# A change to a kernel

A Trainium2 kernel in raw Bass. Each change is traced through the code before it is run; then its result is given, and at the end why.

## The inputs

From the reference program:

~~~python
D_MODEL = 1024
BATCH = 1
SEQ = 512
DEPTH = 2
DEC_BATCH = 8
DEC_SEQ = 8
PAST_LEN = 4096
PAGE_SIZE = 128
N_AB = (DEPTH + 1) // 2
N_C = DEPTH // 2
D_A = D_MODEL // 2
POOL_WINDOWS = (2, 4, 8, 16)
N_POOL_GROUPS = len(POOL_WINDOWS)
POOL_GROUP = D_A // N_POOL_GROUPS
POOL_BUF = max(POOL_WINDOWS) - 1
D_B = D_MODEL // 2
CONV_K = 31
CONV_BUF = CONV_K - 1
D_C = D_MODEL
H_C = 8
CHUNK = 128
D_FF = 2816
FFN_K = 3
FFN_BUF = FFN_K - 1
EPS = 1e-6
kernel_name = "pool_conv_sgu_hybrid_step"
_drawn_inputs = setup_inputs
def setup_inputs(seed: int = 0) -> dict:
    key = jax.random.key(seed)
    ks = jax.random.split(key, 32)
    f32 = jnp.float32
    def nrm(k, shape, scale):
        return jax.random.normal(k, shape, f32) * scale
    return {
        "x_prompt": nrm(ks[0], (BATCH, SEQ, D_MODEL), 1.0),
        "x_sample": nrm(ks[1], (DEC_BATCH, DEC_SEQ, D_MODEL), 1.0),
        "state_pool": nrm(ks[2], (N_AB, DEC_BATCH, POOL_BUF, D_A), 1.0),
        "state_conv": nrm(ks[3], (N_AB, DEC_BATCH, CONV_BUF, D_B), 0.5),
        "state_ffn": nrm(ks[4], (DEPTH, DEC_BATCH, FFN_BUF, 2 * D_FF), 1.0),
        "mix_norm": 1.0 + nrm(ks[5], (DEPTH, D_MODEL), 0.02),
        "w_in_ab": nrm(ks[6], (N_AB, D_MODEL, D_A + 2 * D_B), D_MODEL ** -0.5),
        "pool_w": nrm(ks[7], (N_AB, N_POOL_GROUPS, POOL_GROUP, POOL_GROUP), POOL_GROUP ** -0.5),
        "pool_scale": 0.5 + nrm(ks[8], (N_AB, D_A), 0.05),
        "conv_w": nrm(ks[9], (N_AB, CONV_K, D_B), CONV_K ** -0.5),
        "conv_b": nrm(ks[10], (N_AB, D_B), 0.02),
        "conv_norm_g": 1.0 + nrm(ks[11], (N_AB, D_B), 0.02),
        "conv_norm_b": nrm(ks[12], (N_AB, D_B), 0.02),
        "w_out_ab": nrm(ks[13], (N_AB, D_A + D_B, D_MODEL), (D_A + D_B) ** -0.5),
        "w_in_c": nrm(ks[14], (N_C, D_MODEL, 2 * D_C), D_MODEL ** -0.5),
        "sgu_norm_g": 1.0 + nrm(ks[15], (N_C, D_C), 0.02),
        "sgu_norm_b": nrm(ks[16], (N_C, D_C), 0.02),
        "sgu_w": nrm(ks[17], (N_C, H_C, CHUNK, CHUNK), 0.5 * CHUNK ** -0.5),
        "sgu_bias": 1.0 + nrm(ks[18], (N_C, H_C, CHUNK), 0.1),
        "w_out_c": nrm(ks[19], (N_C, D_C, D_MODEL), D_C ** -0.5),
        "ffn_norm": 1.0 + nrm(ks[20], (DEPTH, D_MODEL), 0.02),
        "w_up": nrm(ks[21], (DEPTH, D_MODEL, 2 * D_FF), D_MODEL ** -0.5),
        "ffn_conv_w": nrm(ks[22], (DEPTH, FFN_K, 2 * D_FF), FFN_K ** -0.5),
        "ffn_conv_b": nrm(ks[23], (DEPTH, 2 * D_FF), 0.02),
        "w_down": nrm(ks[24], (DEPTH, D_FF, D_MODEL), D_FF ** -0.5),
        "final_norm": 1.0 + nrm(ks[25], (D_MODEL,), 0.02),
    }
def setup_inputs(seed=0):
    import zlib
    import numpy as np
    out = dict(_drawn_inputs(seed))
    spreads = {}
    factors = {'conv_b': 3.019,
     'conv_norm_g': 5.11,
     'conv_norm_b': 6.106,
     'sgu_norm_g': 23.207,
     'sgu_norm_b': 23.243,
     'ffn_conv_b': 3.2,
     'final_norm': 22.058,
     'pool_scale': 4.872,
     'ffn_norm': 2.768,
     'sgu_bias': 3.212}
    for name, (base, spread) in spreads.items():
        noise = np.random.default_rng([zlib.crc32(name.encode()), seed]).standard_normal(out[name].shape)
        drawn = base * np.exp(spread * noise) if base else spread * noise
        out[name] = __import__('jax').numpy.asarray(drawn.astype(out[name].dtype))
    for name, factor in factors.items():
        out[name] = (out[name] * factor).astype(out[name].dtype)
    return out
~~~

## The kernel

This version passes the check below. Parts that the changes do not touch are left out, as marked.

~~~python
from contextlib import ExitStack
import concourse.bass as bass
from concourse import mybir
F32 = mybir.dt.float32
F32R = mybir.dt.float32r
ALU = mybir.AluOpType
ACT = mybir.ActivationFunctionType
P = 128
PSUM_BANK = 512
WINDOWS = (2, 4, 8, 16)
def hybrid_trunk(nc, x, params, w_in_ab, pool_w, w_out_ab, w_in_c, w_out_c, w_up, w_down, gate_w, gate_bias,
                 gate_w_samples, pool_state, conv_state, ffn_state, state_pool, state_conv, y_prompt, y_sample,
                 pool_prompt, pool_old, pool_new, conv_prompt, conv_old, conv_new, sgu_v_prompt, sgu_v_sample,
                 ffn_rows):
    _, PR, D = y_prompt.shape
    NS, DS, _ = y_sample.shape
    SM = NS * DS
    T = PR + SM
    HALF = T // 2
    KD = D // P
    DH = D // 2
    KH = DH // P
    KF = w_down.shape[3] // P
    GROUPS = ((0, 8), (8, 8), (16, KF - 16))
    PB = state_pool.shape[2]
    CB = state_conv.shape[2]
    TAPS = CB + 1
    PE_TAPS = 10
    V_TAPS = TAPS - PE_TAPS
    FB = ffn_state.shape[3] // NS
    FK = FB + 1
    CH = PR // P
    EPS = 1e-6
    RT = CH + 1
# ... lines 35 to 39 left out
    AT = {pk: n for n, pk in enumerate(ORDER)}
    BANK = (0, 1, 2, 3, 0, 2, 4, 5, 6, 7, 0, 2, 4, 5, 1, 6, 7, 0, 2, 3, 4, 5, 1, 7, 6, 4, 2, 3)
    HALF_OF = [n % 8 for n in range(24)] + [4, 5, 6, 7]
# ... lines 43 to 66 left out
    RAW = {}
    RAW_SLOT, RAW_COUNT, RAW_FREES = [], [], []
    def raw_tile(slot, frees, unit=None):
# ... lines 70 to 76 left out
    for layer in range(2):
# ... lines 78 to 91 left out
    for c, u in enumerate(PAIR_UNIT):
# ... lines 93 to 96 left out
    def tiles_of(u):
        if U_OUT0 <= u < U_FFN0:
            return KH
        for f in U_FFN:
            for b, (_, n), fast in zip(U_GROUP, GROUPS, FAST):
                if not fast and f + b + 2 * n <= u < f + b + 2 * n + KD:
                    return n
        return KD
# ... lines 105 to 110 stand in the diff
        PC[name] = at
        at += n
    NP0 = PC["conv_w"]
    NPAR = at
    GL = CB + PR + NS * (CB + DS)
    XL = PB + PR + NS * (PB + DS)
    UL = FB + PR + NS * (FB + DS)
    BK = T - HALF + NS * FB
    HB = PR - HALF
    yp_rows = y_prompt.rearrange("b (r p) d -> p (b r) d", p=P)
    ys_rows = y_sample.rearrange("s t d -> (s t) d")
    with ExitStack() as ctx:
        def sb(name, shape, dt=F32):
            return ctx.enter_context(nc.sbuf_tensor(name, shape, dt))
        def sem(name):
            return ctx.enter_context(nc.semaphore(name))
        ctx.enter_context(nc.allow_non_contiguous_dma(reason="small state rows"))
        X = sb("residual", [P, KD, T])
        xh = sb("x_hi", [P, KD, T], F32R)
        xl = sb("x_lo", [P, KD, T], F32R)
        w_raw = [sb(f"w_raw{s}", [P, KD * P]) for s in range(2)]
        w_hi = [sb(f"w_hi{s}", [P, KD * P], F32R) for s in range(4)]
        w_lo = [sb(f"w_lo{s}", [P, KD * P], F32R) for s in range(4)]
        par = sb("params", [P, NPAR])
        state_T = sb("ffn_state_T", [P, 2, 2 * KF, NS * FB])
        ident = sb("ident", [P, P])
        ones = sb("ones", [P, P])
        rstd = sb("rstd", [P, T])
        sq = sb("squares", [P, 2, T])
        sqacc = sb("squares_sum", [P, T])
        poolw = sb("pool_w_sb", [P, KH, P])
        eps = sb("eps", [P, 1])
        table = sb("table", [P, 8])
        std = sb("std", [P, RT])
        rinv = sb("rinv", [P, RT])
# ... lines 146 to 148 left out
        at = -(-nc.sbuf_base // 32) * 32
# ... lines 150 to 153 left out
        hh, hl = placed("h_hi", 0, KD, T), placed("h_lo", KD * T, KD, T)
# ... lines 155 to 178 left out
        new_x = sqacc[:, 0:KH * SM].rearrange("p (a b) -> p a b", a=KH)
        new_glu = sqacc[:, KH * SM:2 * KH * SM].rearrange("p (a b) -> p a b", a=KH)
# ... lines 181 to 184 left out
        stash = cut(F1, (FB + NS * FB), 2 * KF)
        F2 = F1 + (FB + NS * FB) * 2 * KF
        back_raw = cut(F2, KD // 2, HALF)
        F3 = F2 + KD // 2 * HALF
        raw_more = cut(F3, 2, KD * P)
        F4 = F3 + 2 * KD * P
# ... lines 191 to 196 stand in the diff
            at = up[:, j, k:k + 1]
            return bass.AP(at.tensor, at.offset, [[HIDDEN + ARENA, P], [HALF, 2], [1, BK]])
        V = cut(0, KD, T)
        U = cut(KD * T, KD, T)
        v_rows = [cut(F3 + i * RT * P, RT, P) for i in range(2)]
        rstd_v = cut(F3 + 2 * RT * P, T)
        gate_w_T = cut(F4, KD, P)
        gate_b = cut(F4 + KD * P, KD, P)
        block_w = cut(F2, KD, SM)[0:SM]
        PS = ctx.enter_context(nc.psum_tensor("psum", [P, 8, PSUM_BANK], F32))
        acc = lambda slot: PS[:, 2 * slot:2 * slot + 2, 0:HALF]
        S0, S1, M0, M1 = 4, 5, 6, 7
# ... lines 209 to 213 left out
        raws = [w_raw[0][:, :], w_raw[1][:, :], raw_more[:, 0, :], raw_more[:, 1, :]]
# ... lines 215 to 218 left out
        raw_ready = [sem(f"raw_ready{q}") for q in range(4)]
        hi_ready, lo_ready, unit_done, acc_free = sem("w_hi_ready"), sem("w_lo_ready"), sem("unit_done"), sem("acc_free")
# ... lines 221 to 223 left out
        sq_ready, sq_added = sem("sq_ready"), sem("sq_added")
        var_mm, std_ready, rinv_ready, diag_ready = sem("var_mm"), sem("std_ready"), sem("rinv_ready"), sem("diag_ready")
        bc_mm, rstd_ready = sem("bc_mm"), sem("rstd_ready")
# ... lines 227 to 231 left out
        wx_ready, win_step, d_ready = sem("window_x_ready"), sem("win_step"), sem("d_ready")
        pool_scale_ready = sem("pool_scale_ready")
        pool_mm, hh_ready, h_lo_ready = sem("pool_mm"), sem("hh_ready"), sem("h_lo_ready")
        ya_read, ya_hi, ya_ready = sem("ya_read"), sem("ya_hi"), sem("ya_ready")
        mean_mm, cent_ready = sem("mean_mm"), sem("cent_ready")
        csq_ready, csq_added = sem("csq_ready"), sem("csq_added")
        cn_ready, cs_ready = sem("cn_ready"), sem("cs_ready")
        st_out = sem("st_out")
        tap0_ready, tap1_ready, tap_ready = sem("tap0_ready"), sem("tap1_ready"), sem("tap_ready")
        blk_hi, blk_sum, blk_step, blk_ready = sem("block_hi"), sem("block_sum"), sem("block_step"), sem("block_ready")
        w_sum_pool, w_sum = sem("w_sum_pool"), sem("w_sum")
        p1_ready, m_step = sem("p1_ready"), sem("m_step")
        silu_ready, h_ready, pad_ready, stash_ready = sem("silu_ready"), sem("h_ready"), sem("pad_ready"), sem("stash_ready")
        st_ffn, gw_ready = sem("st_ffn"), sem("gate_w_ready")
        vsum = sem("vsum")
        vsq_ready, vsq_added = sem("vsq_ready"), sem("vsq_added")
# ... lines 248 to 254 stand in the diff
        def pcol(name, i):
            if isinstance(i, int):
                return par[:, PC[name] + i:PC[name] + i + 1]
            return par[:, bass.ds(i + PC[name], 1)]
        @block.sync
        def _(sp):
            def load(r, src):
                slot = RAW_SLOT[r]
                earlier = [q for q in range(r) if RAW_SLOT[q] == slot]
                if earlier:
                    sp.wait_ge(lo_ready, RAW_FREES[earlier[-1]])
                sp.dma_start(raws[slot][:, 0:src.shape[1]], src).then_inc(raw_ready[slot], 16)
            for k in range(KD):
                sp.dma_start(X[:, k, :], x[:, k, :]).then_inc(ld_x[k], 16)
# ... lines 269 to 283 left out
            for layer in range(2):
# ... lines 285 to 289 left out
                for (t0, n), rb in zip(GROUPS, R_GROUP):
                    r0 = R_FFN[layer] + rb
                    for t in range(2 * n):
                        if rb == 0 and t == 2 and layer == 0:
                            sp.wait_ge(conv_whole, KH)
                            sp.wait_ge(conv_samples, KH)
                            sp.wait_ge(st_out, 16 * 4)
                        if rb == 0 and t == 2 and layer == 1:
                            sp.wait_ge(vn_ready, KD)
                            sp.wait_ge(z_mm, KD)
                            sp.wait_ge(st_v[0], 16 * KD)
                            sp.wait_ge(st_v[1], 16 * KD)
# ... lines 302 to 313 stand in the diff
            sp.wait_ge(st_v[0], 16 * KD)
            sp.wait_ge(st_v[1], 16 * KD)
            sp.wait_ge(st_y, 16 * RT)
        @block.tensor
        def _(pe):
            def products(q, k, r_at, nk, rh, rl, first, final, slot=None, lo=None):
                for n, (w, r) in enumerate(((w_hi, rh), (w_hi, rl), (w_lo, rh))):
                    if n == 2 and lo is not None:
                        pe.wait_ge(lo_ready, lo + 1)
                    for half in range(2):
                        last = nc.tensor.matmul(PS[:, 2 * (q % 2 if slot is None else slot) + half, 0:HALF], w[q][:, k * P:(k + 1) * P],
# ... lines 325 to 327 left out
            def weights(u, free=None):
                pe.wait_ge(lo_ready, u + 1)
# ... lines 330 to 333 left out
            def unit(q, u, nk, rh, rl, ready=None, base=0, middle=None, r0=0, order=None, free=None):
                weights(u, free)
                order = order or range(nk)
                for at, k in enumerate(order):
                    if ready is not None:
                        pe.wait_ge(ready, base + at + 1)
                    last = products(q, k, r0 + k, nk, rh, rl, at == 0, at == nk - 1)
                    if middle is not None and at == nk // 2:
                        middle()
                last.then_inc(unit_done, 1)
            def two_units(u, nk, rh, rl, ready, base):
                for q in range(2):
                    weights(u + q)
                    for k in range(nk - 1):
                        if q == 0:
                            pe.wait_ge(ready, base + k + 1)
                        products((u + q) % 4, k, k, nk, rh, rl, k == 0, False)
# ... lines 351 to 361 stand in the diff
                pe.wait_ge(diag_ready, r + 1)
                nc.tensor.matmul(PS[:, M0, 0:PR], ones[:, :], diag[:, 0:CH, :], start=True, stop=True)
                nc.tensor.matmul(PS[:, M1, 0:SM], ones[:, :], diag[:, CH, P - SM:P], start=True, stop=True)\
                    .then_inc(bc_mm, 1)
            def norm_sums(n, r, bank=S0, at=0):
                pe.wait_ge(sq_added, (KD - 1) * (n + 1))
                if n == 0:
                    pe.wait_ge(const_ready, 1)
                row_sums(sqacc, bank=bank, at=at).then_inc(var_mm, 1)
            def first_products(q, k):
                if k == 0:
                    pe.wait_ge(hi_ready, q + 1)
                pe.wait_ge(xl_ready, k + 1)
                last = products(q, k, k, KD, xh, xl, k == 0, k == KD - 1, lo=q if k == 0 else None)
                if k == KD - 1:
                    last.then_inc(unit_done, 1)
            def third_unit():
                pe.wait_ge(lo_ready, U_IN0 + 3)
                for k in range(KD):
# ... lines 381 to 384 left out
                    last = products(2, k, k, KD, xh, xl, k == 0, k == KD - 1, 2)
# ... lines 386 to 393 left out
            def conv_taps(c):
# ... lines 395 to 399 left out
                for n in range(PE_TAPS):
                    k = V_TAPS + n
                    pe.wait_ge(tap_w_ready, PE_TAPS * c + n + 1)
                    last = nc.tensor.matmul(PS[:, S0, 0:PR], tap_w[:, n, :], glu[:, c, k:k + PR],
# ... lines 404 to 416 left out
            def conv_mean(c):
                for half in range(2):
                    last = nc.tensor.matmul(PS[:, M0 + half, 0:HALF], ones[:, :],
# ... lines 420 to 446 left out
            for c in range(KH):
                last = conv_mean(c)
# ... lines 449 to 466 left out
            def block_products(ud, nk, blocks):
                half_of_hidden = {1: B11, 5: T1, 2: B21, 3: B22, 6: T2, 7: T3, 4: T4}
                for n, (p, kind) in enumerate(ORDER):
# ... lines 470 to 481 left out
                    for k in range(nk):
                        if block not in (B11, T1):
                            pe.wait_ge(blk_ready, blocks + 2 * nk + 5 * k + block - 1)
                        for a, (ws, rs) in enumerate(((w_hi, bh), (w_hi, bl), (w_lo, bh))):
                            last = nc.tensor.matmul(PS[:, BANK[n], 0:HALF], ws[w][:, cols + k * P:cols + (k + 1) * P],
# ... lines 487 to 489 left out
            def ffn(layer):
                n = 2 * layer + 1
                r = (2, 5)[layer]
                for g, ((t0, nt), ub) in enumerate(zip(GROUPS, U_GROUP)):
                    u0 = U_FFN[layer] + ub
                    ud = u0 + 2 * nt
                    if g == 0:
                        unit(0, u0, KD, xh, xl, xl_ready, KD * n)
                        norm_sums(n, r)
                        def middle():
# ... lines 500 to 502 left out
                        unit(1, u0 + 1, KD, xh, xl, middle=middle)
                    else:
                        unit(0, u0, KD, xh, xl, free=u0 - MS + FREED_AT[AT[3, 5]] + 1)
                        unit(1, u0 + 1, KD, xh, xl)
                    unit(2, u0 + 2, KD, xh, xl)
                    unit(3, u0 + 3, KD, xh, xl)
                    plain_units(u0 + 4, KD, xh, xl, 2 * nt - 4)
# ... lines 510 to 528 stand in the diff
            def middle1():
                spread(3)
            unit(1, U_IN1 + 1, KD, xh, xl, middle=middle1)
            unit(2, U_IN1 + 2, KD, xh, xl)
            unit(3, U_IN1 + 3, KD, xh, xl)
            plain_units(U_IN1 + 4, KD, xh, xl, KD - 4)
            def v_turn(m):
# ... lines 536 to 542 left out
                nc.tensor.transpose(PS[0:SM, M1, 0:P], V[:, m, PR:T], ident[:, :]).then_inc(v_T, 1)
# ... lines 544 to 555 left out
            def v_mean():
                pe.wait_ge(vsum, KD - 1)
                for half in range(2):
                    last = nc.tensor.matmul(PS[:, S0 + half, 0:HALF], ones[:, :],
# ... lines 560 to 571 left out
            unit(0, uu, KD, xh, xl, middle=v_mean)
            unit(1, uu + 1, KD, xh, xl)
            unit(2, uu + 2, KD, xh, xl, middle=v_var)
            spread(4)
            for m in range(3, KD):
                unit(m % 4, uu + m, KD, xh, xl, middle=lambda: turn_and_gate(2 * (m - 3)))
                if m < KD - 1:
                    turn_and_gate(2 * (m - 3) + 1)
            two_units(U_OUT1, KD, hh, hl, h_lo_ready, H_MIX[1])
            unit(2, U_OUT1 + 2, KD, hh, hl)
            unit(3, U_OUT1 + 3, KD, hh, hl)
            plain_units(U_OUT1 + 4, KD, hh, hl, KD - 4)
# ... lines 584 to 597 stand in the diff
            def split_n(u, done=None):
                if u >= N_UNITS:
                    return
                slot, nk, raw = u % 4, tiles_of(u), RAW[u]
                act.wait_ge(raw_ready[RAW_SLOT[raw]], RAW_COUNT[raw] * 16)
                if u >= 4:
                    act.wait_ge(unit_done, u - 3 if done is None else done)
                nc.scalar.activation(w_hi[slot][:, 0:nk * P], raws[RAW_SLOT[raw]][:, 0:nk * P], ACT.Copy).then_inc(hi_ready, 1)
            def norm_in(n, m, r, gname, gi):
                gain_hi(n, m, gname, gi)
                square(n, m, r)
            def gain_hi(n, m, gname, gi):
                act.wait_ge(*((ld_x[m], 16) if n == 0 else (acc_free, X_FINAL[n] + m + 1)))
                nc.scalar.activation(xh[:, m, :], X[:, m, :], ACT.Identity, bias=0.0,
                                     scale=pcol(gname, gi)).then_inc(xh_ready, 1)
            def square(n, m, r):
                if m == 0:
                    if r:
                        act.wait_ge(var_mm, r)
                        act.wait_ge(bc_mm, r)
                    if n == 1:
                        act.wait_ge(st_out, 16 * 4)
                elif m >= 3:
                    act.wait_ge(sq_added, (KD - 1) * n + m - 2)
                if n == 0 and m == 0:
                    nc.scalar.activation(PS[:, M0:M1 + 1, 0:HALF], halves(X[:, m, :]), ACT.Square).then_inc(sq_ready, 1)
                    return
                dst = sqacc[:, :] if m == 0 else sq[:, m % 2, :]
                nc.scalar.activation(dst, X[:, m, :], ACT.Square).then_inc(sq_ready, 1)
            def root(r, width, bank=S0, at=0):
                act.wait_ge(var_mm, r + 1)
                nc.scalar.activation(std[:, :], PS[:, bank, at:at + RT], ACT.Sqrt, bias=eps[:, 0:1],
                                     scale=1.0 / width).then_inc(std_ready, 1)
# ... lines 631 to 647 left out
            for c in range(KH):
                last = nc.scalar.activation(smp(xa[:, c, PB + PR:XL], PB + DS)[:, :, 0:PB], smp(pool_rows[:, c, :], PB),
# ... lines 650 to 652 left out
            for c in range(KH):
                last = nc.scalar.activation(smp(glu[:, c, CB + PR:GL], CB + DS)[:, :, 0:CB], smp(conv_rows[:, c, :], CB),
# ... lines 655 to 660 left out
            def diagonals(c):
# ... lines 662 to 666 left out
                for n in range(PE_TAPS):
                    nc.scalar.activation(tap_w[:, n, :], ident[:, :], ACT.Copy,
                                         scale=pcol("conv_w", (TAPS - PE_TAPS + n) * KH + c)).then_inc(tap_w_ready, 1)
# ... lines 670 to 785 left out
            def ffn(layer):
                n = 2 * layer + 1
                r = (2, 5)[layer]
                for g, ((t0, nt), ub) in enumerate(zip(GROUPS, U_GROUP)):
# ... lines 790 to 828 left out
                    for i in range(nt):
                        for j in range(2):
# ... lines 831 to 842 left out
                            nc.scalar.activation(conv_acc(j), window(j, 0), ACT.Identity,
                                                 bias=pcol("ffn_conv_b", ti + layer * 2 * KF),
                                                 scale=pcol("ffn_conv_w", ti + layer * FK * 2 * KF)).then_inc(tap0_ready, 1)
# ... lines 846 to 848 left out
                    if FAST[g]:
# ... lines 850 to 852 left out
                        def second_copy():
                            act.wait_ge(tap_ready, (nt + c0) * 2)
                            copy_p1(ud, 1)
                        blocks_hi(nt - 1, second_copy)
                        for m in range(8, MS):
                            if m in (AT[2, 1] + 8, AT[3, 1] + 4):
                                copy_p1(ud, 2 if m < 24 else 3)
                            block_hi(layer, g, m)
                        for q, m in enumerate((18, 20, 26)):
                            split_n(ud + MS + q, ud + m)
# ... lines 863 to 873 stand in the diff
                                act.dma_start(block_w, gate_w_samples).then_inc(ld_gw, 16)
# ... lines 875 to 895 stand in the diff
                if m == 0:
                    act.wait_ge(bc_mm, 4)
                    act.wait_ge(var_mm, 4)
                elif m >= 3:
                    act.wait_ge(vsq_added, m - 2)
                dst = sqacc[:, :] if m == 0 else sq[:, m % 2, :]
                nc.scalar.activation(dst, V[:, m, :], ACT.Square).then_inc(vsq_ready, 1)
            split_n(U_IN1 + 3)
            root(3, D)
            take_rstd(3, rstd)
            split_n(U_IN1 + 4)
            for m in range(2, KD):
                split_n(U_IN1 + m + 3)
            def v_affine(m):
                act.wait_ge(vn_ready, m + 1)
                nc.scalar.activation(V[:, m, :], V[:, m, :], ACT.Identity, bias=pcol("sgu_norm_b", m),
                                     scale=pcol("sgu_norm_g", m)).then_inc(va_ready, 1)
# ... lines 913 to 943 left out
            for m in range(1, KD):
                if m % 2:
                    split_n(uu + 7 + m // 2)
# ... lines 947 to 949 left out
            uz_hi(KD - 2)
            uz_hi(KD - 1)
            for m in range(KD):
# ... lines 953 to 967 stand in the diff
            pool.wait_ge(const_ready, 1)
            nc.gpsimd.affine_select(out=ident[:, :], in_=ones[:, :], compare_op=ALU.is_equal, fill=0.0, base=0,
                                    pattern=[[-1, P]], channel_multiplier=1).then_inc(ident_ready, 1)
            nc.gpsimd.memset(eps[:, :], EPS).then_inc(const_ready, 1)
            at = 0
            for w in WINDOWS:
                for j in range(w - 1):
                    nc.gpsimd.memset(corr[:, at:at + 1], w / (j + 1)).then_inc(corr_ready, 1)
                    at += 1
            def split_n(u):
                if u >= N_UNITS:
                    return
                slot, nk = u % 4, tiles_of(u)
                pool.wait_ge(hi_ready, u + 1)
                nc.gpsimd.tensor_tensor(w_lo[slot][:, 0:nk * P], raws[RAW_SLOT[RAW[u]]][:, 0:nk * P],
                                        w_hi[slot][:, 0:nk * P].bitcast(F32), ALU.subtract).then_inc(lo_ready, 1)
# ... lines 984 to 988 left out
            def windows(n):
# ... lines 990 to 997 left out
                src, lo, width = xa[:, g, :], 0, 1
                for level in range(g + 1):
# ... lines 1000 to 1005 left out
                    src, width = dst, 2 * width
# ... lines 1007 to 1051 left out
            def block_sum(layer, g, p, kind):
# ... lines 1053 to 1057 left out
                first, second = raws[RAW_SLOT[r]], raws[RAW_SLOT[r + 1]]
# ... lines 1059 to 1075 left out
            def ffn(layer):
                for g, ((t0, nt), ub) in enumerate(zip(GROUPS, U_GROUP)):
# ... lines 1078 to 1097 left out
                    for i in range(nt):
                        for j in range(2):
# ... lines 1100 to 1109 left out
                            pool.wait_ge(acc_free, u + 1)
                            dst = stash[:, :, ti]
                            nc.gpsimd.tensor_copy(dst[:, 0:FB], up[:, j, PR:PR + FB]).then_inc(stash_ready, 1)
                            nc.gpsimd.tensor_copy(dst[:, FB:].rearrange("p (s r) -> p s r", r=FB),
                                                  smp(up[:, j, FB + PR:UL], FB + DS)[:, :, DS:DS + FB]).then_inc(stash_ready, 1)
                    if FAST[g]:
                        for m in range(5, MS):
                            block_lo(layer, g, m)
                            if m == AT[0, 7]:
                                block_sum(layer, g, 1, 6)
# ... lines 1120 to 1127 stand in the diff
                if m == 2:
                    pool.wait_ge(ld_gw, 32)
                    nc.gpsimd.affine_select(out=gate_w_T, in_=gate_w_T, compare_op=ALU.is_ge, fill=0.0, base=0,
                                            pattern=[[0, KD], [1, P]], channel_multiplier=-1).then_inc(gw_ready, 1)
                    nc.gpsimd.affine_select(out=block_w, in_=block_w, compare_op=ALU.is_ge, fill=0.0, base=0,
                                            pattern=[[0, KD], [1, SM]], channel_multiplier=-1).then_inc(gw_ready, 1)
                if m == 1:
                    pool.wait_ge(acc_free, U_IN1 + 2)
                    pool.wait_ge(bc_mm, 4)
                    nc.gpsimd.tensor_tensor(sq[:, 0, :], V[:, 0, :], V[:, 1, :], ALU.add).then_inc(vsum, 1)
                elif m > 1:
                    pool.wait_ge(acc_free, U_IN1 + m + 1)
                    pool.wait_ge(vsum, m - 1)
                    nc.gpsimd.tensor_tensor(sq[:, 0, :], sq[:, 0, :], V[:, m, :], ALU.add).then_inc(vsum, 1)
            uu = U_IN1 + KD
            for m in range(2 * KD):
                split_n(uu + m + 3)
            pool.wait_ge(xl_ready, 4 * KD)
            pool.wait_ge(st_v[0], 16 * KD)
            pool.wait_ge(st_v[1], 16 * KD)
            pool.wait_ge(z_mm, KD)
# ... lines 1149 to 1154 stand in the diff
                dve.wait_ge(xh_ready, KD * n + m + 1)
                nc.vector.scalar_tensor_tensor(out=xl[:, m, :], in0=X[:, m, :], scalar=pcol(gname, gi),
                                               in1=xh[:, m, :].bitcast(F32), op0=ALU.mult, op1=ALU.subtract)\
                    .then_inc(xl_ready, 1)
            def add_square(n, m):
                dve.wait_ge(sq_ready, KD * n + m + 1)
                if m > 1:
                    dve.wait_ge(sq_added, (KD - 1) * n + m - 1)
                nc.vector.tensor_tensor(sqacc[:, :], sqacc[:, :], sq[:, m % 2, :], ALU.add).then_inc(sq_added, 1)
            def residual(u, m):
                dve.wait_ge(unit_done, u + 1)
                nc.vector.tensor_tensor(halves(X[:, m, :]), acc(u % 2), halves(X[:, m, :]), ALU.add)\
                    .then_inc(acc_free, 1)
            def factors(r):
                dve.wait_ge(std_ready, r + 1)
                nc.vector.reciprocal(rinv[:, :], std[:, :]).then_inc(rinv_ready, 1)
                dve.wait_ge(rinv_ready, r + 1)
                if r < 6:
                    for t in range(RT):
                        last = nc.vector.tensor_scalar(diag[:, t, :], ident[:, :], rinv[:, t:t + 1], None, ALU.mult)
                    last.then_inc(diag_ready, 1)
# ... lines 1176 to 1366 left out
            def ffn(layer):
                n = 2 * layer + 1
                r = (2, 5)[layer]
                for g, ((t0, nt), ub) in enumerate(zip(GROUPS, U_GROUP)):
# ... lines 1371 to 1483 left out
                    if FAST[g]:
# ... lines 1485 to 1517 left out
                        take_p3(3)
                        take_p6(3)
                        take_p7(3)
# ... lines 1521 to 1532 stand in the diff
            dve.wait_ge(rstd_ready, 4)
            for m in range(KD):
                scaled(U_IN1 + m, V[:, m, :])
# ... lines 1536 to 1538 left out
            def v_norm(m):
                nc.vector.tensor_tensor(V[:, m, :], V[:, m, :], rstd_v[:, :], ALU.mult).then_inc(vn_ready, 1)
            def z_bias(m):
                dve.wait_ge(z_mm, m + 1)
                nc.vector.tensor_tensor(V[:, m, 0:PR].rearrange("p (c i) -> p c i", c=CH),
                                        PS[:, S0, :].rearrange("p (c i) -> p c i", c=CH),
                                        gate_b[:, m:m + 1, :].to_broadcast([P, CH, P]), ALU.add).then_inc(zb_ready, 1)
                nc.vector.tensor_tensor(smp(V[:, m, PR:T]), smp(PS[:, S1, 0:SM]),
                                        gate_b[:, m:m + 1, 0:DS].to_broadcast([P, NS, DS]), ALU.add).then_inc(zb_ready, 1)
# ... lines 1548 to 1592 left out
            uz_lo(KD - 1)
            for m in range(KD):
                residual(U_OUT1 + m, m)
                x_lo(3, m, "ffn_norm", KD + m)
# ... lines 1597 to 1611 stand in the diff
            ("ffn_conv_w", 2 * FK * 2 * KF), ("ffn_conv_b", 2 * 2 * KF)]
def kernel(**inputs):
    import numpy as np
# ... lines 1615 to 1677 left out
    rows = o["ffn_rows"].transpose(0, 2, 3, 1).reshape(2, 1 + ns, fb, 2 * kf * P)
# ... lines 1679 to 1681 left out
~~~

## The check

Each version is built for the chip and then run in the instruction-level simulator with its race detector on. The run must end, and the outputs must be finite and agree with the reference within bounds. A version can fail by a data race, a semaphore race, a deadlock, NaN or inf, wrong values, a read of memory that it has not written, or a refusal by the build. The simulator fills memory that was never written with NaN and refuses most reads of bytes that still belong to an earlier tile. The race detector takes semaphore waits and drains, with what follows from them, as order. Queue order serves between TensorE's matmuls and transposes, except in the row-tile case below; on another engine it does not order a compute instruction's write after an earlier compute instruction's read, whatever the distance. It also counts as data races, when nothing orders them, two engines on one PSUM bank and 32-partition quadrant, reads included; two matmuls from different row tiles of one tiling mode into one bank and quadrant; and two Pool instructions in which different Q7 cores both read or both write the same 16 partitions, the cores being counted from each operand's start partition. A wait on an engine's compute instruction covers its earlier compute instructions. Most reads of SBUF or PSUM bytes last written under another tensor's name are refused, padding included.

## Change 1, to the kernel above

~~~diff
--- before.py
+++ after.py
@@ -105,6 +105,7 @@
     H_MIX = (0, KH + GROUPS[-1][1])
     H_FFN = (KH, KH + GROUPS[-1][1] + KD)
     X_FINAL = (None, U_OUT0 + KD, U_IN1 - KD, U_OUT1, N_UNITS - KD)
+    LAST = (((P * 2, T), range(2, RT)), ((0, P * 2), range(2)))
     PC = {}
     at = 0
     for name, n in param_tiles(KD, KH, KF, TAPS, FK):
@@ -191,6 +192,9 @@
         w_sums = cut(F4, 4, KD // 2 * P)
         p1_copy = [up[:, q, FB:FB + HALF] for q in range(2)]
         u2 = back_raw[:, 0, :]
+        KL = GROUPS[-1][1] * P
+        last_hi, last_lo = ([w[m][:, :] for m in range(4)]
+                            + [v[:, :, :].rearrange("p k t -> p (k t)")[:, m * KL:(m + 1) * KL] for m in range(4)] for w, v in ((w_hi, xh), (w_lo, xl)))
         xg = cut(0, 2, T)
         y_rows = cut(2 * T, RT, D)
         def window(j, k):
@@ -248,7 +252,8 @@
         vn_ready, va_ready, v_T = sem("vn_ready"), sem("va_ready"), sem("v_T")
         vrow_ready, st_v, z_mm, zb_ready = sem("vrow_ready"), [sem("st_v0"), sem("st_v1")], sem("z_mm"), sem("zb_ready")
         uz_ready = sem("uz_ready")
-        y_row_done = sem("y_row_done")
+        y_row_done, y_left, y_right = sem("y_row_done"), sem("y_left"), sem("y_right")
+        xg_last = sem("xg_last")
         xg_ready, y_T, yrow_ready, y_scaled, st_y = sem("xg_ready"), sem("y_T"), sem("yrow_ready"), sem("y_scaled"), sem("st_y")
         st_state = sem("st_state")
         block = ctx.enter_context(nc.Block())
@@ -302,12 +307,14 @@
                         load(r0 + t, w_up[layer, 2 * t0 + t])
                     for m in range(KD):
                         load(r0 + 2 * n + m, w_down[layer, m, :, t0 * P:(t0 + n) * P])
-            for n, r in enumerate((0, 2, CH)):
+            for n, r in enumerate(LAST[0][1]):
                 sp.wait_ge(y_row_done, n + 1)
                 if r < CH:
                     sp.dma_start(yp_rows[:, r, :], y_rows[:, r, :]).then_inc(st_y, 16)
                 else:
                     sp.dma_start(ys_rows, y_rows[P - SM:P, CH, :]).then_inc(st_y, 16)
+            sp.wait_ge(y_scaled, 2)
+            sp.dma_start(yp_rows[:, 0, :], y_rows[:, 0, :]).then_inc(st_y, 16)
             sp.wait_ge(st_state, 16 * 2)
             sp.wait_ge(st_out, 16 * 4)
             sp.wait_ge(st_ffn, 16 * 2)
@@ -351,11 +358,11 @@
                 pe.wait_ge(ready, base + nk)
                 for q in range(2):
                     products((u + q) % 4, nk - 1, nk - 1, nk, rh, rl, False, True).then_inc(unit_done, 1)
-            def row_sums(src, first=True, final=True, bank=S0, at=0):
-                for r in range(RT):
+            def row_sums(src, first=True, final=True, bank=S0, at=0, rows=range(RT)):
+                for r in rows:
                     lo = r * P if r < CH else T - P
                     last = nc.tensor.matmul(PS[:, bank, at + r:at + r + 1], src[:, lo:lo + P], ones[:, 0:1],
-                                            start=(first and r == 0), stop=(final and r == RT - 1),
+                                            start=(first and r == rows[0]), stop=(final and r == rows[-1]),
                                             skip_group_check=True)
                 return last
             def spread(r):
@@ -510,19 +517,20 @@
                     if FAST[g]:
                         block_products(ud, nt // 2, (layer * sum(FAST) + g) * 7 * KD // 2)
                         continue
-                    two_units(ud, nt, hh, hl, h_lo_ready, H_FFN[layer])
                     if layer == 0:
+                        two_units(ud, nt, hh, hl, h_lo_ready, H_FFN[layer])
                         unit(2, ud + 2, nt, hh, hl)
                         unit(3, ud + 3, nt, hh, hl)
                         for q in range(4):
                             unit(q, ud + 4 + q, nt, hh, hl)
-            def out_rows(j, m):
-                pe.wait_ge(xg_ready, m + 1)
-                if not isinstance(m, int) or m:
-                    pe.wait_ge(yrow_ready, m * 2)
-                for r in range(CH):
-                    nc.tensor.transpose(PS[:, M0, r * P:(r + 1) * P], xg[:, j, r * P:(r + 1) * P], ident[:, :])
-                nc.tensor.transpose(PS[:, M1, 0:P], xg[:, j, T - P:T], ident[:, :]).then_inc(y_T, 1)
+            def out_rows(n):
+                pe.wait_ge(*((xg_ready, n + 1) if n < 2 * KD - 1 else (xg_last, 1)))
+                if n >= 2:
+                    pe.wait_ge(yrow_ready, n - 1)
+                for a, r in enumerate(LAST[n // KD][1]):
+                    lo = r * P if r < CH else T - P
+                    last = nc.tensor.transpose(PS[:, M0 + n % 2, a * P:(a + 1) * P], xg[:, n % 2, lo:lo + P], ident[:, :])
+                last.then_inc(y_T, 1)
             ffn(0)
             unit(0, U_IN1, KD, xh, xl, xl_ready, KD * 2)
             norm_sums(2, 3)
@@ -584,14 +592,40 @@
             ffn(1)
             ud = N_UNITS - KD
             nt = GROUPS[-1][1]
-            for m in range(2, KD):
-                unit(m % 4, ud + m, nt, hh, hl, middle=lambda: out_rows(m % 2, m - 2))
-            out_rows(0, KD - 2)
-            pe.wait_ge(sq_added, (KD - 1) * 4 + KD - 2)
-            row_sums(sqacc, final=False)
-            pe.wait_ge(sq_ready, KD * 5)
-            row_sums(sq[:, 1, :], first=False).then_inc(var_mm, 1)
-            out_rows(1, KD - 1)
+            def last_products(n, ks):
+                m, (lo, hi) = n % KD, LAST[n // KD][0]
+                for k in ks:
+                    for a, (ws, rs) in enumerate(((last_hi, hh), (last_hi, hl), (last_lo, hh))):
+                        last = nc.tensor.matmul(PS[:, n % 4, 0:hi - lo], ws[m][:, k * P:(k + 1) * P], rs[:, k, lo:hi],
+                                                start=(k == 0 and a == 0), stop=(k == nt - 1 and a == 2))
+                return last
+            for n in range(4):
+                pe.wait_ge(lo_ready, ud + n + 1)
+                pe.wait_ge(acc_free, ud - 1 + n // 2)
+                pe.wait_ge(h_lo_ready, H_FFN[1] + nt - 1)
+                last_products(n, range(nt - 1))
+            pe.wait_ge(h_lo_ready, H_FFN[1] + nt)
+            for n in range(4):
+                last_products(n, [nt - 1]).then_inc(unit_done, 1)
+            for n in range(4, 2 * KD):
+                if n < KD:
+                    pe.wait_ge(lo_ready, ud + n + 1)
+                pe.wait_ge(acc_free, ud + n - 3)
+                last_products(n, range(nt // 2))
+                for q in ((0, 1) if n == 4 else (2, 3) if n == 5 else (n - 2,)):
+                    out_rows(q)
+                if n == KD + 1:
+                    pe.wait_ge(sq_added, (KD - 1) * 4 + KD - 2)
+                    row_sums(sqacc, final=False, rows=LAST[0][1])
+                    pe.wait_ge(sq_ready, KD * 5)
+                    row_sums(sq[:, 1, :], first=False, rows=LAST[0][1]).then_inc(var_mm, 1)
+                last_products(n, range(nt // 2, nt)).then_inc(unit_done, 1)
+            out_rows(2 * KD - 2)
+            pe.wait_ge(sq_added, (KD - 1) * 4 + 2 * (KD - 2))
+            row_sums(sqacc, final=False, bank=S1, rows=LAST[1][1])
+            pe.wait_ge(sq_ready, KD * 6)
+            row_sums(sq[:, 1, :], first=False, bank=S1, rows=LAST[1][1]).then_inc(var_mm, 1)
+            out_rows(2 * KD - 1)
         @block.scalar
         def _(act):
             act.dma_start(par[:, 0:NP0], params[:, 0:NP0]).then_inc(ld_p0, 16)
@@ -863,11 +897,11 @@
                         continue
                     product_hi(nt - 1)
                     table_for(4 + layer, ACT.Sqrt)
-                    for m in range(KD):
+                    for m in range(0 if layer else KD):
                         split_n(ud + m + 3)
                         if m == 0:
-                            act.wait_ge(stash_ready, 2 * 2 * KF * (layer + 1))
-                            act.dma_start(ffn_rows[layer], stash).then_inc(st_ffn, 16)
+                            act.wait_ge(stash_ready, 2 * 2 * KF)
+                            act.dma_start(ffn_rows[0], stash).then_inc(st_ffn, 16)
                         if layer == 0:
                             if m == 4:
                                 act.dma_start(gate_w_T, gate_w).then_inc(ld_gw, 16)
@@ -875,21 +909,42 @@
                                 act.dma_start(gate_b.rearrange("p h i -> p (h i)"),
                                               gate_bias.to_broadcast([P, KD * P])).then_inc(ld_gb, 16)
                             norm_in(2, m, r + 1, "mix_norm", KD + m)
-                        else:
-                            if m >= 2:
-                                take_y(m - 2)
-                            act.wait_ge(acc_free, X_FINAL[4] + m + 1)
-                            square(4, m, r + 1)
-                            nc.scalar.activation(xg[:, m % 2, :], X[:, m, :], ACT.Identity, bias=0.0,
-                                                 scale=pcol("final_norm", m)).then_inc(xg_ready, 1)
-                if layer == 1:
-                    take_y(KD - 2)
-            def take_y(m):
-                act.wait_ge(y_T, m + 1)
-                nc.scalar.activation(y_rows[:, 0:CH, m * P:(m + 1) * P],
-                                     PS[:, M0, :].rearrange("p (r c) -> p r c", r=CH), ACT.Copy).then_inc(yrow_ready, 1)
-                nc.scalar.activation(y_rows[P - SM:P, CH, m * P:(m + 1) * P], PS[P - SM:P, M1, 0:P], ACT.Copy)\
-                    .then_inc(yrow_ready, 1)
+                    if layer == 1:
+                        last_stage(ud)
+            def last_split(ud, m):
+                r = RAW[ud + m]
+                act.wait_ge(raw_ready[RAW_SLOT[r]], RAW_COUNT[r] * 16)
+                act.wait_ge(unit_done, ud - 3 + m if m < 4 else ud)
+                nc.scalar.activation(last_hi[m][:, 0:KL], raws[RAW_SLOT[r]][:, 0:KL], ACT.Copy).then_inc(hi_ready, 1)
+            def last_stage(ud):
+                for n in range(2 * KD):
+                    for q in range(2 * n + 3, min(2 * n + 5, KD)):
+                        last_split(ud, q)
+                    if n == 0:
+                        act.wait_ge(stash_ready, 2 * 2 * KF * 2)
+                        act.dma_start(ffn_rows[1], stash).then_inc(st_ffn, 16)
+                    m, (lo, hi) = n % KD, LAST[n // KD][0]
+                    act.wait_ge(acc_free, ud + n + 1)
+                    if n == 0:
+                        act.wait_ge(var_mm, 6)
+                        act.wait_ge(bc_mm, 6)
+                    if m >= 3:
+                        act.wait_ge(sq_added, (KD - 1) * 4 + (n // KD) * (KD - 2) + m - 2)
+                    nc.scalar.activation(sqacc[:, lo:hi] if m == 0 else sq[:, m % 2, lo:hi], X[:, m, lo:hi],
+                                         ACT.Square).then_inc(sq_ready, 1)
+                    if n < 2 * KD - 1:
+                        if n >= 2:
+                            act.wait_ge(y_T, n - 1)
+                        nc.scalar.activation(xg[:, n % 2, lo:hi], X[:, m, lo:hi], ACT.Identity, bias=0.0,
+                                             scale=pcol("final_norm", m)).then_inc(xg_ready, 1)
+                    if n == KD + 1:
+                        last_root(0, S0)
+                last_root(1, S1)
+            def last_root(part, bank):
+                act.wait_ge(var_mm, 7 + part)
+                a, b = LAST[part][1][0], LAST[part][1][-1] + 1
+                nc.scalar.activation(std[:, a:b], PS[:, bank, a:b], ACT.Sqrt, bias=eps[:, 0:1], scale=1.0 / D)\
+                    .then_inc(std_ready, 1)
             ffn(0)
             def v_square(m):
                 act.wait_ge(cent_ready, KH + m + 1)
@@ -953,15 +1008,14 @@
                 split_n(U_OUT1 + m + 3)
                 norm_in(3, m, 5, "ffn_norm", KD + m)
             ffn(1)
-            root(6, D)
-            take_y(KD - 1)
-            act.wait_ge(rinv_ready, 7)
-            act.wait_ge(yrow_ready, 2 * KD)
-            for r in (1, 3):
-                nc.scalar.activation(y_rows[:, r, :], y_rows[:, r, :], ACT.Copy, scale=rinv[:, r:r + 1])\
-                    .then_inc(y_scaled, 1)
-                act.wait_ge(y_scaled, (r + 1) // 2)
-                act.dma_start(yp_rows[:, r, :], y_rows[:, r, :]).then_inc(st_y, 16)
+            act.wait_ge(rinv_ready, 8)
+            act.wait_ge(yrow_ready, 2 * KD - 1)
+            nc.scalar.activation(y_rows[:, 1, 0:D // 2], y_rows[:, 1, 0:D // 2], ACT.Copy, scale=rinv[:, 1:2])\
+                .then_inc(y_left, 1)
+            act.wait_ge(y_left, 1)
+            act.wait_ge(y_row_done, 4)
+            act.wait_ge(y_right, 1)
+            act.dma_start(yp_rows[:, 1, :], y_rows[:, 1, :]).then_inc(st_y, 16)
         @block.gpsimd
         def _(pool):
             nc.gpsimd.memset(ones[:, :], 1.0).then_inc(const_ready, 1)
@@ -1120,8 +1174,14 @@
                         for q in range(3):
                             split_n(ud + MS + q)
                         continue
-                    for m in range(KD):
-                        split_n(ud + m + 3)
+                    for m in range(3, KD + (0 if layer else 3)):
+                        if layer == 0:
+                            split_n(ud + m)
+                            continue
+                        r = RAW[ud + m]
+                        pool.wait_ge(hi_ready, ud + m + 1)
+                        nc.gpsimd.tensor_tensor(last_lo[m][:, 0:KL], raws[RAW_SLOT[r]][:, 0:KL],
+                                                last_hi[m][:, 0:KL].bitcast(F32), ALU.subtract).then_inc(lo_ready, 1)
             ffn(0)
             for m in range(KD):
                 split_n(U_IN1 + m + 3)
@@ -1149,6 +1209,15 @@
             pool.wait_ge(zb_ready, 2 * KD)
             nc.gpsimd.memset(up[:, :, 0:FB], 0.0).then_inc(pads_zero, 1)
             ffn(1)
+            pool.wait_ge(rinv_ready, 7)
+            pool.wait_ge(yrow_ready, KD)
+            for r in LAST[0][1]:
+                rows = y_rows[:, r, :]
+                nc.gpsimd.tensor_scalar(rows, rows, rinv[:, r:r + 1], None, ALU.mult).then_inc(y_row_done, 1)
+            pool.wait_ge(rinv_ready, 8)
+            pool.wait_ge(yrow_ready, 2 * KD - 1)
+            rows = y_rows[:, 1, D // 2:D - P]
+            nc.gpsimd.tensor_scalar(rows, rows, rinv[:, 1:2], None, ALU.mult).then_inc(y_right, 1)
         @block.vector
         def _(dve):
             def x_lo(n, m, gname, gi):
@@ -1521,12 +1590,63 @@
                         take_p4(3)
                         continue
                     product_lo(nt - 1)
+                    if layer:
+                        last_stage(ud)
+                        continue
                     for m in range(KD):
                         residual(ud + m, m)
-                        if layer == 0:
-                            x_lo(2, m, "mix_norm", KD + m)
-                        if 0 < m < KD - layer:
-                            add_square(2 * layer + 2, m)
+                        x_lo(2, m, "mix_norm", KD + m)
+                        if m:
+                            add_square(2, m)
+            def last_stage(ud):
+                def last_residual(n):
+                    m, (lo, hi) = n % KD, LAST[n // KD][0]
+                    dve.wait_ge(unit_done, ud + n + 1)
+                    nc.vector.tensor_tensor(X[:, m, lo:hi], PS[:, n % 4, 0:hi - lo], X[:, m, lo:hi], ALU.add)\
+                        .then_inc(acc_free, 1)
+                def last_square(n):
+                    m, (lo, hi) = n % KD, LAST[n // KD][0]
+                    dve.wait_ge(sq_ready, KD * 4 + n + 1)
+                    if m > 1:
+                        dve.wait_ge(sq_added, (KD - 1) * 4 + (n // KD) * (KD - 2) + m - 1)
+                    nc.vector.tensor_tensor(sqacc[:, lo:hi], sqacc[:, lo:hi], sq[:, m % 2, lo:hi], ALU.add)\
+                        .then_inc(sq_added, 1)
+                def take_rows(n):
+                    m, rows = n % KD, LAST[n // KD][1]
+                    dve.wait_ge(y_T, n + 1)
+                    nc.vector.tensor_copy(y_rows[:, rows[0]:rows[-1] + 1, m * P:(m + 1) * P],
+                                          PS[:, M0 + n % 2, 0:len(rows) * P].rearrange("p (r c) -> p r c", c=P))\
+                        .then_inc(yrow_ready, 1)
+                def last_factors(part):
+                    a, b = LAST[part][1][0], LAST[part][1][-1] + 1
+                    dve.wait_ge(std_ready, 7 + part)
+                    nc.vector.reciprocal(rinv[:, a:b], std[:, a:b]).then_inc(rinv_ready, 1)
+                for n in range(2 * KD - 1):
+                    last_residual(n)
+                    for q in (() if n < 4 else (0, 1) if n == 4 else (2, 3) if n == 5 else (n - 2,)):
+                        take_rows(q)
+                    if n % KD not in (0, KD - 1):
+                        last_square(n)
+                    if n == KD + 2:
+                        last_factors(0)
+                n = 2 * KD - 1
+                take_rows(n - 2)
+                last_residual(n)
+                lo, hi = LAST[1][0]
+                dve.wait_ge(acc_free, ud + n + 1)
+                dve.wait_ge(y_T, n - 1)
+                nc.vector.tensor_scalar(xg[:, 1, lo:hi], X[:, KD - 1, lo:hi], pcol("final_norm", KD - 1), None, ALU.mult)\
+                    .then_inc(xg_last, 1)
+                take_rows(n - 1)
+                last_factors(1)
+                dve.wait_ge(rinv_ready, 8)
+                dve.wait_ge(y_T, n + 1)
+                for r in range(2):
+                    nc.vector.tensor_scalar(y_rows[:, r, D - P:D], PS[:, M1, r * P:(r + 1) * P], rinv[:, r:r + 1], None,
+                                            ALU.mult).then_inc(y_row_done if r else y_scaled, 1)
+                dve.wait_ge(yrow_ready, 2 * KD - 1)
+                nc.vector.tensor_scalar(y_rows[:, 0, 0:D - P], y_rows[:, 0, 0:D - P], rinv[:, 0:1], None, ALU.mult)\
+                    .then_inc(y_scaled, 1)
             ffn(0)
             dve.wait_ge(st_ffn, 16)
             factors(3)
@@ -1597,15 +1717,6 @@
                 if m:
                     add_square(3, m)
             ffn(1)
-            factors(6)
-            dve.wait_ge(yrow_ready, 2 * KD)
-            for n, r in enumerate((0, 2, CH)):
-                if r < CH:
-                    rows = y_rows[:, r, :]
-                    nc.vector.tensor_scalar(rows, rows, rinv[:, r:r + 1], None, ALU.mult).then_inc(y_row_done, 1)
-                else:
-                    rows = y_rows[P - SM:P, CH, :]
-                    nc.vector.tensor_scalar(rows, rows, rinv[P - SM:P, CH:CH + 1], None, ALU.mult).then_inc(y_row_done, 1)
 def param_tiles(KD, KH, KF, TAPS, FK):
     return [("mix_norm", 2 * KD), ("ffn_norm", 2 * KD), ("final_norm", KD), ("pool_scale", KH), ("conv_b", KH),
             ("conv_norm_g", KH), ("conv_norm_b", KH), ("sgu_norm_g", KD), ("sgu_norm_b", KD), ("conv_w", TAPS * KH),
~~~

### Trace

1. The diff, in order.
 - `LAST`: part 0 is columns 256:576 with rows 2,3,4; part 1 is columns 0:256 with rows 0,1.
 - `KL` = 6*128 = 768. `last_hi`/`last_lo` are four `w_hi`/`w_lo` slots plus four 768-wide cuts of `xh`/`xl`.
 - New semaphores `y_left`, `y_right`, `xg_last`.
 - SP: waits `y_row_done` 1, 2, 3 for rows 2, 3, 4, then `y_scaled` 2 for row 0.
 - `row_sums` gains `rows`.
 - PE: `two_units` only for layer 0; `out_rows(n)` into banks 6/7; `last_products` into banks 0-3; sums into S0, then S1.
 - ACT: `last_split`, `last_stage`, `last_root`, and the tail scaling half of row 1.
 - Pool: low halves of units 3..7, three row scalings on `y_row_done`, part of row 1 on `y_right`.
 - DVE: `last_stage` replaces residual/add_square, `factors(6)` and the old row scalings.

2. Weight slots. Do the cuts of `xh` fit and are they free? `xh` has 8*576 = 4608 columns and four cuts need 3072. `last_split` for m >= 4 runs after `act.wait_ge(unit_done, ud)`, so every unit reading `xh`/`xl` has finished. Pool writes `last_lo` after `hi_ready` ud+m+1, which follows. ACT splits q = 3,4 at n=0, 5,6 at n=1 and 7 at n=2; Pool runs 3..7. The orders agree. Units 0..2 come from earlier splits. The old `unit(m % 4, ud + m, ...)` shows ud is a multiple of 4, so slots match. Closed.

3. Accumulator banks. For n=0,1 PE waits `acc_free` ud-1 (unit ud-2, banks 0,1); for n=2,3 it waits ud (unit ud-1, banks 2,3). For n=4 it waits ud+1, residual 0 on bank 0; for n=15 it waits ud+12, residual 11 on bank 3. Outputs are 320 or 256 fp32, inside one bank. k=0..4 needs `h_lo_ready` base+5 and the last k needs base+6; both are waited. Closed.

4. Squares. `sq_ready` starts at 32 and reaches 40 at n=7, 48 at n=15. Adds are m=1..6 per part, so `sq_added` goes 28 to 34 to 40. ACT at n=3 waits 29, the add of n=1; at n=15 it waits 28+6+5 = 39, the add of n=13. PE waits 34 and 40, then 40 and 48. Part 1 uses columns 0:256, disjoint from part 0's pending reads. Closed.

5. Sums in PSUM. `start` is set at r == rows[0] only. The Trainium skill's PSUM page says the first matmul's flag clears the bank's written bits, so the other fresh columns overwrite and the `sq` pass adds. Part 0 fills S0 columns 2:5, part 1 fills S1 columns 0:2, and `last_root` reads exactly those. `var_mm` and `std_ready` go 6, 7, 8. Closed.

6. Transposes. `out_rows(n)` writes bank 6+n%2. For n >= 2 it waits `yrow_ready` n-1, the copy of n-2. PE issues 0,1 at n=4, 2,3 at n=5, then n-2 up to 13 at n=15, then 14 and 15. DVE copies in the same order. ACT rewrites an `xg` slot after `y_T` n-1. The last `xg` slot is DVE's after `y_T` 14, and PE takes it through `xg_last`. Row 4 uses columns 448:576, inside part 0. Closed.

7. Does the start deadlock? ACT n=2 needs `y_T` 1 before its `xg` write. PE gives it midway in n=4, needing `lo_ready` ud+5 (split at ACT n=0), `acc_free` ud+1 and `xg_ready` 1. `out_rows(1)` needs `xg_ready` 2, given by ACT n=1. DVE at n=3 waits `sq_ready` 36, so it needs ACT n=2 past `y_T` 1, which is available. A middle trip, n=9: PE's `out_rows(7)` needs `xg_ready` 8 and `yrow_ready` 6, then `sq_ready` 40; all precede DVE's residual 9. ACT's `last_root(0)` then meets `var_mm` 7. At the end DVE gives `acc_free` ud+16, ACT squares n=15, PE sums, ACT gives `std_ready` 8, and DVE goes on to `y_T` 16. No cycle.

8. First `y_rows` writes move to DVE. Are Pool's stash copies before them? `take_rows(0)` waits `y_T` 1, PE waited `xg_ready` 1, and ACT waited `stash_ready` 176 before that. Closed.

9. Row scaling and its semaphores. Pool, after `rinv_ready` 7 and `yrow_ready` 8, runs
 `nc.gpsimd.tensor_scalar(rows, rows, rinv[:, r:r + 1], None, ALU.mult).then_inc(y_row_done, 1)`
 for rows 2,3,4: three increments. DVE at its end runs
 `.then_inc(y_row_done if r else y_scaled, 1)`
 so r=1 is a fourth increment of the same semaphore from another engine. SP waits `y_row_done` 1, 2, 3 and takes each as "row 2, 3, 4 scaled".

10. Can DVE's increment come before Pool's third? Its waits are `rinv_ready` 8 (its own), `y_T` 16 (PE) and `std_ready` 8 (ACT). PE's waits in the last stage lead to `xg_ready`, `xg_last`, `yrow_ready`, `acc_free`, `sq_ready`, `sq_added`, `h_lo_ready` and `lo_ready`; the last is Pool's, but from the weight splits before the row scalings. ACT waits in `last_stage` on DVE, PE, `raw_ready` and Pool's earlier `stash_ready`. No wait in the chain covers any of Pool's three row instructions. DVE does not wait on SP's `y_row_done` waits or its stores either. Thus the DVE increment is unordered with Pool's three and with SP's three waits.

11. What follows? With Pool at two increments and DVE's arrived, SP's wait for 3 passes and `ys_rows` is stored from an unscaled or half-scaled row 4. Likely timing favours Pool: it has five half-units of matmuls to finish three rows. That is no order, and between two engines the detector takes only waits and drains, with what follows from them, as order. ACT's wait for 4 needs all four increments and is sound; SP's waits are not.

12. Remaining tail. `y_scaled` is incremented twice, by DVE only, and SP waits 2, covering both pieces of row 0. Row 1 is covered by `y_left`, `y_right` and `y_row_done` 4 over columns 0:512, 512:896 and 896:1024. `st_y` gets four SP stores and one ACT store, 80 = 16*RT. Closed.

13. Weighing. Slots, banks, counts and liveness close. The fault is `y_row_done`, shared by Pool and DVE while SP waits on intermediate values that different increments can meet. It stands on every schedule as a missing order, although values would probably be right in one timed run. The forecast is a semaphore race; the associated data race on row 4 is the same fault's second face.

Verdict before the run: it fails with a semaphore race (chance of passing: 17 in 100).

### Result

The version failed with a semaphore race.

~~~text
SemaphoreRace: DVE (I-14335) increments semaphore 193:y_row_done from 3 to 4 and is not ordered after SP (I-451)'s wait for it >= 1, which can be met by Pool (I-11392) (incremented it to 1) and also by this update: on hardware the wait may pass after either.
~~~

## Trying a fix

Steps 9 to 11 found this. DVE I-14335, the `r` = 1 increment, moves `y_row_done` from 3 to 4; SP I-451 waits for 1, meant for Pool I-11392's row 2. Row 1's increment needs another semaphore; `y_right`, waited on only by ACT, can count both right pieces.

~~~diff
--- before.py
+++ after.py
@@ -1014,6 +1014,5 @@
                 .then_inc(y_left, 1)
             act.wait_ge(y_left, 1)
-            act.wait_ge(y_row_done, 4)
-            act.wait_ge(y_right, 1)
+            act.wait_ge(y_right, 2)
             act.dma_start(yp_rows[:, 1, :], y_rows[:, 1, :]).then_inc(st_y, 16)
         @block.gpsimd
@@ -1644,5 +1643,5 @@
                 for r in range(2):
                     nc.vector.tensor_scalar(y_rows[:, r, D - P:D], PS[:, M1, r * P:(r + 1) * P], rinv[:, r:r + 1], None,
-                                            ALU.mult).then_inc(y_row_done if r else y_scaled, 1)
+                                            ALU.mult).then_inc(y_right if r else y_scaled, 1)
                 dve.wait_ge(yrow_ready, 2 * KD - 1)
                 nc.vector.tensor_scalar(y_rows[:, 0, 0:D - P], y_rows[:, 0, 0:D - P], rinv[:, 0:1], None, ALU.mult)\
~~~

`y_row_done` now has only Pool's three increments, in the order of SP's waits. `y_right` gets one increment from Pool and one from DVE; ACT waits for the total of 2, so neither can stand in for the other. ACT's dropped wait covered rows 2 to 4, which its store never reads. The main risk is another race or a wrong value that the first report hid. Chance of passing: 84 in 100.

The patched version passed the check.

The pass confirms, for the checker, that moving the `r` = 1 increment to `y_right` removes the race and that no second fault was hidden; the patched version was not run on a chip. The patch cures the fault and gives up no overlap. The forecast says that the dropped wait "covered rows 2 to 4"; it also covered DVE's strip of row 1, which ACT's store reads and which `y_right` 2 now covers.

## Why change 1 failed

The deciding rule is the check's semaphore-race rule, shown in the message: an increment that a wait for at least a count did not count, and that can meet the wait in place of one that it counted, must be ordered after that wait, or after the increments that it counted. DVE's was ordered after neither. Before change 1, DVE alone made the three increments of `y_row_done`.

A chip could be harmed: if DVE's increment came early, a wait would pass one row too soon and SP would store a row that is not fully scaled. In the simulated run DVE's increment came last, which suggests but does not ensure that order on a chip; neither version was run on one.

The trace in hindsight. Steps 9 and 10 decided it, and both hold: they count four increments from two engines against SP's waits for 1, 2 and 3, and follow DVE's wait chain without reaching Pool's scalings. Step 11's view that timing favours Pool is an estimate, though the simulated order agrees with it. Step 13 names row 4 for the accompanying data race; rows 2 and 3 are exposed by the same missing order through the waits for 1 and 2. The pass of the patched version settles, for the checker only, the doubts that steps 2 to 8 and 12 closed about slots, banks, counts and deadlock.

To carry over. When a change moves part of a sequence to another engine, list every producer of each semaphore whose intermediate values are waited on. An increment from a second engine that can meet one of those waits in place of a counted one must be ordered after those waits, or after the increments that they count, or go to another semaphore; a wait for the full total alone is safe.
